# A change to a kernel

A Trainium2 kernel in raw Bass. Each change is traced through the code before it is run; then its result is given, and at the end why.

## The inputs

From the reference program:

~~~python
D_MODEL = 1024
BATCH = 1
SEQ = 1024
DEPTH = 2
DEC_BATCH = 8
DEC_SEQ = 4
PAST_LEN = 1024
PAGE_SIZE = 128
N_A = max(1, DEPTH // 2)
N_B = DEPTH - N_A
A_KDIM = 128
A_HEADS = D_MODEL // A_KDIM
A_VDIM = D_MODEL // A_HEADS
A_HK = A_HEADS * A_KDIM
A_HV = A_HEADS * A_VDIM
HGRN_CHUNK = 64
SB_HEAD_DIM = 64
SB_HEADS = D_MODEL // SB_HEAD_DIM
SB_HD = SB_HEADS * SB_HEAD_DIM
SB_BLOCK = 128
SB_BIAS_INIT = -6.0
D_FF = ((8 * D_MODEL // 3 + 255) // 256) * 256
PLE_DIM = 256
EPS = 1e-6
kernel_name = "yoco_hgrn2_stickbreaking_step"
_drawn_inputs = setup_inputs
def setup_inputs(seed: int = 0) -> dict:
    key = jax.random.key(seed)
    ks = jax.random.split(key, 32)
    n_pages = PAST_LEN // PAGE_SIZE
    n_used = DEC_BATCH * n_pages
    n_pool = n_used + n_used // 4
    f32 = jnp.float32
    def nrm(k, shape, scale=1.0):
        return jax.random.normal(k, shape, f32) * scale
    def gain(k, shape):
        return 1.0 + 0.02 * jax.random.normal(k, shape, f32)
    perm = jax.random.permutation(ks[0], n_pool).astype(jnp.int32)
    page_table = perm[:n_used].reshape(DEC_BATCH, n_pages)
    return {
        "x_prompt": nrm(ks[1], (BATCH, SEQ, D_MODEL)),
        "x_sample": nrm(ks[2], (DEC_BATCH, DEC_SEQ, D_MODEL)),
        "p_prompt": nrm(ks[3], (DEPTH, BATCH, SEQ, PLE_DIM)),
        "p_sample": nrm(ks[4], (DEPTH, DEC_BATCH, DEC_SEQ, PLE_DIM)),
        "state_hgrn": nrm(ks[5], (N_A, DEC_BATCH, A_HEADS, A_KDIM, A_VDIM), 0.3),
        "cache_k": nrm(ks[6], (n_pool, PAGE_SIZE, SB_HEADS, SB_HEAD_DIM)),
        "cache_v": nrm(ks[7], (n_pool, PAGE_SIZE, SB_HEADS, SB_HEAD_DIM)),
        "page_table": page_table,
        "a_lb": nrm(ks[8], (N_A + 1, A_HK), 0.1),
        "w_a_in": nrm(ks[9], (N_A, D_MODEL, 2 * A_HK + 2 * A_HV), D_MODEL ** -0.5),
        "g_a_onorm": gain(ks[10], (N_A, A_HV)),
        "w_a_o": nrm(ks[11], (N_A, A_HV, D_MODEL), A_HV ** -0.5),
        "g_kv": gain(ks[12], (D_MODEL,)),
        "w_kv": nrm(ks[13], (D_MODEL, 2 * SB_HD), D_MODEL ** -0.5),
        "w_b_q": nrm(ks[14], (N_B, D_MODEL, SB_HD), D_MODEL ** -0.5),
        "w_b_o": nrm(ks[15], (N_B, SB_HD, D_MODEL), SB_HD ** -0.5),
        "sb_bias": SB_BIAS_INIT + nrm(ks[24], (N_B, SB_HEADS), 0.1),
        "g_mix": gain(ks[16], (DEPTH, D_MODEL)),
        "g_ffn": gain(ks[17], (DEPTH, D_MODEL)),
        "w_ffn_in": nrm(ks[18], (DEPTH, D_MODEL, 2 * D_FF), D_MODEL ** -0.5),
        "w_ffn_out": nrm(ks[19], (DEPTH, D_FF, D_MODEL), D_FF ** -0.5),
        "g_ple": gain(ks[20], (DEPTH, D_MODEL)),
        "w_ple_in": nrm(ks[21], (DEPTH, PLE_DIM, D_MODEL), PLE_DIM ** -0.5),
        "w_ple_gate": nrm(ks[22], (DEPTH, D_MODEL, D_MODEL), D_MODEL ** -0.5),
        "g_final": gain(ks[23], (D_MODEL,)),
    }
def setup_inputs(seed=0):
    import zlib
    import numpy as np
    out = dict(_drawn_inputs(seed))
    spreads = {}
    factors = {'g_a_onorm': 5.338,
     'g_kv': 8.235,
     'sb_bias': 64.0,
     'g_mix': 2.714,
     'g_ffn': 3.393,
     'g_ple': 64.0,
     'g_final': 8.468,
     'w_b_q': 8.0,
     'w_b_o': 8.0}
    for name, (base, spread) in spreads.items():
        noise = np.random.default_rng([zlib.crc32(name.encode()), seed]).standard_normal(out[name].shape)
        drawn = base * np.exp(spread * noise) if base else spread * noise
        out[name] = __import__('jax').numpy.asarray(drawn.astype(out[name].dtype))
    for name, factor in factors.items():
        out[name] = (out[name] * factor).astype(out[name].dtype)
    return out
~~~

## The kernel

This version passes the check below. Parts that the changes do not touch are left out, as marked.

~~~python
from contextlib import ExitStack, contextmanager
from dataclasses import dataclass
import numpy as np
import concourse.bass as bass
from concourse import mybir
F32 = mybir.dt.float32
F32R = mybir.dt.float32r
BF16 = mybir.dt.bfloat16
I32 = mybir.dt.int32
ALU = mybir.AluOpType
ACT = mybir.ActivationFunctionType
AX_X = mybir.AxisListType.X
P = 128
D = 1024
KT = D // P
TP = 1024
NB, QS = 8, 4
TS = NB * QS
T = TP + TS
G = 3
GW = T // G
# ... lines 22 to 26 left out
HEADS_B = 16
PAIRS = HEADS_B // 2
HD = 64
# ... lines 30 to 32 left out
SLAB = 8 * P
TILES_A = TP // P
HALVES = (1, 2, 4, 8, 16, 32, 64)
LOW = 6
BLK = 32
READY = len(HALVES) + 2
LEVELS = len(HALVES) + 1
SUM_AFTER = (0, 3, 4)
BIG = 1e30
RING = 6
# ... lines 43 to 49 stand in the diff
N_Q = 8
N_O = 8
BEFORE = N_A + E_F + N_P + N_KV + N_Q
NSLAB = N_A + N_F + N_P + N_KV + N_Q + N_O + N_F + N_P
CHUNK = 512
# ... lines 55 to 57 left out
FULL = CHUNK // P
# ... lines 59 to 70 left out
    steps, units = [], {}
# ... lines 72 to 84 left out
        at = 16 * group + (0, 4, 8, 12)[phase]
        for n, place in enumerate((3, 4, 6, 7, 9, 10) if phase < 2 else (2, 3, 4, 5, 6, 7, 9, 10)):
            units[own[place]] = (at + n // LANES, n % LANES)
    return steps, units
ATT, HALF_AFTER = attention_steps()
# ... lines 90 to 136 left out
class Count:
    def __init__(self):
        self.n = 0
        self.off = 0
    def up(self, k=1):
        self.n += k
        return self.n + self.off
    def at(self):
        return self.n + self.off
# ... lines 146 to 155 left out
def turns(eng, reps, peel, **counts):
    for t in range(peel):
        yield t
    with eng.Fori(peel, reps) as i, looped(i - peel, reps - peel, **counts):
        yield i
def wait(eng, sem, value):
    if isinstance(value, int) and value <= 0:
        return
    eng.wait_ge(sem, value)
def yoco_step(nc, wstream, xT, pT, state, kT_cache, v_cache, table, lbT, gains, g_on, sb_bias, bias_rows,
              yT, st_prompt, st_sample, kT_out, vT_out):
    with ExitStack() as ctx:
# ... lines 168 to 170 left out
            return ctx.enter_context(nc.semaphore(name))
        h_scratch = nc.dram_tensor("h_scratch", [P, KT, T], F32, kind="Internal").ap()
        qT_scratch = nc.dram_tensor("qT_scratch", [D, T], F32, kind="Internal").ap()
        psum = ctx.enter_context(nc.psum_tensor("psum", [P, 8, 512], F32))
# ... lines 175 to 181 stand in the diff
        ah = sb("ah", [P, 2, T], F32R)
        al = sb("al", [P, 2, T], F32R)
        rstd = sb("rstd", [P, T])
        ident = sb("ident", [P, P])
        ones = sb("ones", [P, P])
        gain = sb("gain", [P, 8, KT])
# ... lines 188 to 195 left out
        WORK = 12900
        work_at = -(-nc.sbuf_base // 32) * 32
        work = sb("work", [P, WORK])
        class Carve:
            def __init__(self, place=None, size=WORK):
                self.at, self.place, self.size = 0, work if place is None else place, size
            def take(self, *shape):
                n = int(np.prod(shape))
                v = self.place[:, self.at:self.at + n]
                self.at += n
                assert self.at <= self.size, (self.at, self.size)
                if len(shape) == 2:
                    return v.rearrange("p (a b) -> p a b", a=shape[0])
                if len(shape) == 3:
                    return v.rearrange("p (a b c) -> p a b c", a=shape[0], b=shape[1])
                return v
        s_const = sem("s_const")
        landed_d = sem("landed_d")
        t_done = sem("t_done")
# ... lines 215 to 217 left out
        sx_in = sem("sx_in")
        sx_sum = sem("sx_sum")
        sx_hi = sem("sx_hi")
        sx_done = sem("sx_done")
# ... lines 222 to 227 left out
        w_ready = sem("w_ready")
        w_used = sem("w_used")
        unit_done = sem("unit_done")
        unit_free = sem("unit_free")
# ... lines 232 to 234 left out
        ssq_done = sem("ssq_done")
# ... lines 236 to 272 left out
        a_ready = sem("a_ready")
# ... lines 274 to 299 left out
        turned = sem("turned")
# ... lines 301 to 321 left out
        low = kd_flat[:, 0:2 * 2 * TILES_A * BLK].rearrange("p (a l c t) -> p a l c t", a=2, l=2, c=TILES_A)
# ... lines 323 to 327 left out
        w.at = 7184
        first_sq = [w.take(KT, GW), w.take(KT, GW)]
        first_ssq = OG[1].rearrange("p (g t) -> p g t", g=G)
        mask1 = sb("mask1", [P, P], BF16)
        lowmask = sb("lowmask", [P, LOW, BLK], BF16)
        w = Carve()
        ssq = w.take(G, GW)
# ... lines 335 to 348 stand in the diff
        sq = [sq0, sq1]
        ssq_row = ssq.rearrange("p g t -> p (g t)")
        gate_rows = [gate_s, up_s]
        wp_at = -(-nc.sbuf_base // 32) * 32
        wp = sb("wp", [P, 2, PK * P], F32R)
        zt = nc.alloc_sbuf_tensor_at("zt", [P, QUART], F32, offset=wp_at)
        w = Carve()
        weights = w.take(3 * LANES, CHUNK).rearrange("p (r e) k -> p r e k", e=LANES)
        remains = [w.take(LANES, CHUNK + 1) for _ in range(3)]
# ... lines 358 to 390 left out
        U_F1 = U_O + 4 * G + ROUNDS * (2 * 8 + KT * G) + KT * G
        U_P1 = U_F1 + KT * 6
        STORES = 3 * KT // 2
        G_MIX0, G_FFN0, G_PLE0, G_KV, G_MIX1, G_FFN1, G_PLE1, G_FIN = range(8)
        def cols(g):
            return slice(g * GW, (g + 1) * GW)
# ... lines 397 to 408 stand in the diff
            def next(self):
                self.ring += 1
                return bank[(self.ring - 1) % RING]
        def sample_out(group, e, half):
            rows = slice(half * HD, (half + 1) * HD)
            flat_bank = psum[:, :, :].rearrange("p a b -> p (a b)")
            start = (3 + e) * CHUNK
            src = flat_bank[rows, start:start + 4 * (P + 8)].rearrange("p (b x) -> p b x", b=4)[:, :, 0:P]\
                .rearrange("p b (i r) -> p i b r", i=4)[:, :, :, half * QS:(half + 1) * QS]
# ... lines 418 to 421 left out
        def split_order(late):
            first = [(g, k) for g in range(G - 1) for k in range(KT - late)]
            first += [(g, k) for k in range(KT - late, KT) for g in range(G - 1)]
            return first + [(G - 1, k) for k in range(KT)]
        def vslot(s):
            return vpg[:, s, :] if s < VRING - 1 else vlast
        block = ctx.enter_context(nc.Block())
        @block.sync
        def _(sp):
# ... lines 431 to 437 stand in the diff
                wait(sp, w_ready, made.up() - 2)
                sp.dma_start(raw[:, slot, 0:width], slab_of_stream(width)).then_inc(landed[slot], 16)
            def load_pairs(pairs):
                with sp.Fori(0, pairs) as i, looped(i, pairs, n=(n, 2), made=(made, 2)):
                    load_slab(0)
                    load_slab(1)
            def load_when(slot, ready):
# ... lines 445 to 463 stand in the diff
            load_x(0)
            load_slab(0)
            load_x(1)
# ... lines 467 to 480 left out
            def load_rows(src, j):
                n = loads.up()
                sp.dma_start(raw[:, (n - 1) % 2, :], src[j * P:(j + 1) * P, 0:TP]).then_inc(kqv_in[(n - 1) % 2], 16)
            def load_unit(u):
                wait(sp, half_used, LANES * (u - 1))
                group, n = divmod(u, 16)
                src = kT_cache if n < 8 else v_cache
                sample, half = (n % 4, 1 - n // 4) if n < 8 else ((n - 8) // 2, n % 2)
# ... lines 489 to 545 left out
        def _(pool):
            own = Count()
            def did(ins):
                ins.then_inc(s_const, 1)
                pool.wait_ge(s_const, own.up())
# ... lines 551 to 562 left out
            n, ring, made, downs, tees = Count(), Count(), Count(), Count(), Count()
# ... lines 564 to 566 left out
            def divide(src, hi, lo):
                i = made.up()
                pool.sem_inc(split_go, 1)
                nc.gpsimd.tensor_copy(hi, src).then_inc(split_hi, 1)
                pool.wait_ge(split_hi, i)
                nc.gpsimd.tensor_tensor(lo, src, flat(hi), ALU.subtract).then_inc(w_ready, 1)
            def parts(slot, hi, lo, width=SLAB):
                arrived(slot)
                divide(raw[:, slot, 0:width], hi, lo)
            def split(slot, place=None):
                i = ring.up()
                wait(pool, w_used, i - 1 if not isinstance(i, int) or i > 2 else 0)
                place = slot if place is None else place
# ... lines 580 to 584 left out
            b11, b21 = raw[:, 0, 0:QUART], raw[:, 0, QUART:SLAB]
            b12, b22 = raw[:, 1, 0:QUART], raw[:, 1, QUART:SLAB]
            def quarter(src, s, used):
                pool.wait_ge(w_used, used)
                ring.up()
                at = slice(s % 2 * QUART, (s % 2 + 1) * QUART)
                divide(src, wh[:, s // 2, at], wl[:, s // 2, at])
            def combine(out, a, b, op):
                nc.gpsimd.tensor_tensor(out, a, b, op).then_inc(t_done, 1)
# ... lines 594 to 602 stand in the diff
                arrived(1)
                pool.wait_ge(w_ready, made.at())
# ... lines 605 to 632 stand in the diff
                        split(i % 2, m % 2)
                        continue
                    if m:
                        pool.wait_ge(unit_done, unit + (2 * m + 1) * G)
                    parts(i % 2, wp[:, 0, :], wp[:, 1, :], PK * P)
# ... lines 638 to 654 left out
            pool.wait_ge(ssq_done, G)
# ... lines 656 to 700 left out
            for j in range(PAIRS):
                if j + 1 < PAIRS:
                    split_pair(j + 1)
                for out in range(PAIRS // 2 * j, PAIRS // 2 * (j + 1)):
                    part = out % (PAIRS // 2)
# ... lines 706 to 717 left out
        def _(act):
            own, sqs, nsums = Count(), Count(), Count()
            units = Count()
            def did(ins):
                ins.then_inc(aself, 1)
                act.wait_ge(aself, own.up())
# ... lines 724 to 730 left out
            def cast_x(gi, g, k):
                nc.scalar.activation(xh[:, k, cols(g)], h[:, k, cols(g)], ACT.Copy,
                                     scale=gain[:, gi, k:k + 1]).then_inc(xh_done, 1)
# ... lines 734 to 773 left out
            def mix(hd):
# ... lines 775 to 798 left out
                for n, at in enumerate((slice(0, 512), slice(512, TP), slice(TP, T))):
                    act.wait_ge(pe_o, 3 * hd + n + 1)
                    nc.scalar.activation(o[:, at], bank[5 + n][:, 0:at.stop - at.start], ACT.Copy).then_inc(o_copied, 1)
# ... lines 802 to 807 left out
                nc.scalar.activation(orst, orst, ACT.Exp, scale=-0.5).then_inc(orstd_done, 1)
# ... lines 809 to 819 left out
            gates, prods, ples = Count(), Count(), Count()
# ... lines 821 to 823 left out
                    nc.scalar.activation(gate_s[:, cols(g)], gate_s[:, cols(g)], func).then_inc(gate_act, 1)
            def hi_parts(buf):
                for g in range(G):
# ... lines 827 to 861 stand in the diff
            def hi_part(buf, g):
                nc.scalar.activation(ah[:, buf, cols(g)], up_s[:, cols(g)], ACT.Copy).then_inc(a_hi, 1)
            def strassen(buf, before):
                act.wait_ge(unit_free, before + 4)
                silu(0)
                act.wait_ge(unit_free, before + 5)
                silu(2)
                act.wait_ge(gate1_in, ones_in.up())
# ... lines 870 to 873 left out
                hi_part(buf, 0)
                act.wait_ge(unit_free, before + 8)
                hi_part(buf, 2)
# ... lines 877 to 889 stand in the diff
                    first_copied()
                    strassen(1, units.at())
                    units.up(8)
                last = KT // 2
                return units.up(last * G), [units.up(last) for g in range(G)]
            firsts = Count()
# ... lines 896 to 900 left out
            def ple_start(gi, layer, first, ready):
                act.dma_start(praw, pT[bass.ds(layer, 1), :, :, :].rearrange("o p k t -> (o p) k t")).then_inc(p_in, 16)
                act.wait_ge(unit_free, first)
                for k in range(KT // 2):
                    cast_x(gi, 0, k)
                for g in range(G):
                    act.wait_ge(unit_free, ready[g])
                    if g == G - 1:
                        act.wait_ge(p_in, 16 * ples.up())
                        nc.scalar.activation(ah[:, :, :], praw, ACT.Copy).then_inc(a_hi, 1)
# ... lines 911 to 915 left out
                for g in range(G):
                    act.wait_ge(gate_in, firsts.up())
# ... lines 918 to 1023 left out
            def copy_turned(event):
                kind, n = event
                act.wait_ge(turned, TURN[event] + 1)
                if kind == "new values":
                    out, src = vn.rearrange("p (a b) -> p a b", a=2), psum[0:TS, 3:5, :]
                elif kind == "values":
                    if n >= 2:
                        act.wait_ge(av_done, PER_PAIR * (n - 1))
                    out, src = v8[:, n % 2, :].rearrange("p (a b) -> p a b", a=2), psum[:, 3:5, :]
                elif kind == "weights" and not ATT[n].sample:
                    o = ORDINAL[n]
                    wait(act, av_done, o - 1)
                    out, src = wT[:, o % 2, :, 0:ATT[n].width], psum[:, 3:5, 0:ATT[n].width]
                elif kind == "weights" and ATT[n].part == 2:
                    out, src = nT[0:TS, :, :], psum[0:TS, 3:5, 0:P]
                else:
                    half = ATT[n].part
                    out = sT[:, FULL * half:FULL * half + FULL, :, :].rearrange("p c e r -> p e c r")
                    src = psum[:, 3:5, :].rearrange("p e (c r) -> p e c r", c=FULL)
# ... lines 1043 to 1047 left out
            for slot in range(SLOTS):
                if slot < NATT:
                    gates_of(slot, 0)
                for event in transposed_in(slot):
# ... lines 1052 to 1055 left out
                    for e in range(LANES):
                        for half in range(2):
                            at, src = sample_out(event[1], e, half)
# ... lines 1059 to 1063 left out
                if i is not None:
# ... lines 1065 to 1067 left out
                    half = ATT[i].query % 4 // 2
# ... lines 1069 to 1083 left out
        def _(dve):
            own, units = Count(), Count()
            xhs, sqs, rst = Count(), Count(), Count()
            def did(ins):
                ins.then_inc(dself, 1)
                dve.wait_ge(dself, own.up())
# ... lines 1090 to 1311 left out
            def up_and_split(buf):
                for g in range(G):
                    dve.wait_ge(unit_done, units.up())
                    nc.vector.tensor_tensor(up_s[:, cols(g)], banks.next()[:, 0:GW], rstd[:, cols(g)], ALU.mult)\
# ... lines 1316 to 1318 left out
                    nc.vector.tensor_tensor(up_s[:, cols(g)], up_s[:, cols(g)], gate_s[:, cols(g)], ALU.mult)\
                        .then_inc(a_prod, 1)
                for g in range(G):
                    dve.wait_ge(a_hi, his.up())
                    nc.vector.tensor_tensor(al[:, buf, cols(g)], up_s[:, cols(g)], flat(ah[:, buf, cols(g)]),
# ... lines 1324 to 1366 stand in the diff
                evacuated()
                dve.wait_ge(m1_copied, m1s.up())
                nc.vector.tensor_tensor(u2, u2, X2, ALU.add).then_inc(unit_free, 1)
            def by_rstd(g):
                dve.wait_ge(gate_act, gates.up())
                did(nc.vector.tensor_tensor(gate_s[:, cols(g)], gate_s[:, cols(g)], rstd[:, cols(g)], ALU.mult))
            def times_gate(g):
                nc.vector.tensor_tensor(up_s[:, cols(g)], up_s[:, cols(g)], gate_s[:, cols(g)], ALU.mult).then_inc(a_prod, 1)
            def a_rest(buf, g):
                dve.wait_ge(a_hi, his.up())
                nc.vector.tensor_tensor(al[:, buf, cols(g)], up_s[:, cols(g)], flat(ah[:, buf, cols(g)]),
                                        ALU.subtract).then_inc(a_ready, 1)
            def strassen(buf):
                dve.wait_ge(unit_free, units.at())
                evacuated()
                nc.vector.tensor_tensor(u3, u2, X3, ALU.add).then_inc(unit_free, 1)
                dve.wait_ge(unit_free, units.at())
                evacuated()
                nc.vector.tensor_tensor(up_s[:, cols(1)], u3, X4, ALU.add).then_inc(unit_free, 1)
                evacuated()
                nc.vector.tensor_tensor(gate_s[:, cols(0)], X1, rstd[:, cols(0)], ALU.mult).then_inc(unit_free, 1)
                evacuated()
                nc.vector.tensor_tensor(gate_s[:, cols(2)], GG, rstd[:, cols(2)], ALU.mult).then_inc(unit_free, 1)
                by_rstd(0)
                evacuated()
                nc.vector.tensor_tensor(gate_s[:, cols(1)], u2, X3, ALU.add).then_inc(unit_free, 1)
# ... lines 1393 to 1399 left out
                nc.vector.tensor_tensor(up_s[:, cols(0)], u2, X4, ALU.add).then_inc(unit_free, 1)
                dve.wait_ge(unit_free, units.at())
                times_gate(0)
                evacuated()
                nc.vector.tensor_tensor(up_s[:, cols(2)], GU, gate_s[:, cols(2)], ALU.mult).then_inc(unit_free, 1)
                a_rest(buf, 1)
# ... lines 1406 to 1428 stand in the diff
                half = KT // 2
                for n in range(half):
                    add_to_h(n)
                for n in range(half):
                    add_unit(half + n, 0)
                    rest_of_x(next_gi, 0, n)
                for n in range(half):
                    rest_of_x(next_gi, 0, half + n)
                    add_unit(half + n, 1)
# ... lines 1438 to 1444 left out
            def p_rest():
                dve.wait_ge(a_hi, his.up())
                nc.vector.tensor_tensor(al[:, :, :], praw, flat(ah[:, :, :]), ALU.subtract).then_inc(a_ready, 1)
            def gate_evac(n, g):
                dve.wait_ge(unit_done, units.up())
                nc.vector.tensor_tensor(gate_rows[n % 2][:, cols(g)], banks.next()[:, 0:GW], rstd[:, cols(g)], ALU.mult)\
                    .then_inc(unit_free, 1)
            def gated(n, g):
                row = gate_rows[n % 2][:, cols(g)]
                dve.wait_ge(gate_act, gates.up())
                dve.wait_ge(unit_done, units.up())
                did(nc.vector.tensor_tensor(row, row, banks.next()[:, 0:GW], ALU.mult))
                nc.vector.tensor_tensor(h[:, n, cols(g)], h[:, n, cols(g)], row, ALU.add).then_inc(unit_free, 1)
# ... lines 1458 to 1560 left out
            for slot in range(SLOTS):
                if slot < NATT:
# ... lines 1563 to 1565 left out
                    if not s.first:
# ... lines 1567 to 1570 left out
                        if s.sample:
                            dve.wait_ge(carry_done, carries.at())
                            before = carry.rearrange("p (e o) -> p e o", o=1)
                        else:
                            w = ATT[i - 1].width
                            before = remain(i - 1)[:, :, CHUNK - w:CHUNK - w + 1]
# ... lines 1577 to 1593 left out
                for event in transposed_in(slot):
                    if event[0] == "outputs":
                        dve.wait_ge(copied, TURN[event] + 1)
                        for e in range(LANES):
                            for half in range(2):
                                at, src = sample_out(event[1], e, half)
# ... lines 1600 to 1613 left out
        def _(pe):
            slabs, units, xs, norms = Count(), Count(), Count(), Count()
# ... lines 1616 to 1624 left out
            def exact(out, slot, tile, mh, ml, first, last, resumed=False):
                ws = slice(tile * P, (tile + 1) * P)
                ins = mm(out, wh[:, slot, ws], mh, start=first, stop=False, skip_group_check=resumed)
                if fresh[0]:
                    ins.then_inc(w_used, 1)
                    fresh[0] = False
                mm(out, wh[:, slot, ws], ml, start=False, stop=False, skip_group_check=resumed)
                return mm(out, wl[:, slot, ws], mh, start=False, stop=last, skip_group_check=resumed)
# ... lines 1633 to 1808 left out
            ars = Count()
            def first_units(slot):
# ... lines 1811 to 1816 left out
                pe.wait_ge(a_ready, ars.up(G))
                for n, g, b in held:
                    exact(b[:, 0:GW], slot, 2 * n + 1, ah[:, 1, cols(g)], al[:, 1, cols(g)], False, True)\
                        .then_inc(unit_done, 1)
            def pair(last):
# ... lines 1822 to 1830 left out
                        for n in range(KT // 2):
                            unit_pair(slot, n, g)
                else:
# ... lines 1834 to 1840 stand in the diff
            def four(out, s, operand, first, last, resumed=False):
                for k in range(4):
                    ins = exact(out, s // 2, s % 2 * 4 + k, operand(0, k), operand(1, k), first and k == 0, last and k == 3,
                                resumed)
                return ins
            def x_block(half, g):
# ... lines 1847 to 1852 stand in the diff
                pe.wait_ge(unit_free, before - 4)
                four(X1, 0, x_block(0, 0), True, True).then_inc(m1_done, 1)
                pe.wait_ge(unit_free, before - 3)
# ... lines 1856 to 1862 stand in the diff
                before = units.at()
                part()
                pe.wait_ge(unit_free, gu)
                four(GU, 2, x_block(0, 2), True, False)
                part()
                pe.wait_ge(unit_free, x3)
                four(X3, 3, block_of(S3), True, True).then_inc(unit_done, 1)
                part()
                pe.wait_ge(unit_free, x4)
                four(X4, 0, block_of(S1), True, True).then_inc(unit_done, 1)
                part()
                pe.wait_ge(m1_copied, firsts.up())
                four(X1, 1, x_block(1, 0), False, True, True).then_inc(unit_done, 1)
                four(GG, 1, x_block(1, 2), False, True).then_inc(unit_done, 1)
                part()
                pe.wait_ge(unit_free, before + 1)
                four(X3, 2, x_block(1, 1), False, True, True).then_inc(unit_done, 1)
# ... lines 1880 to 1916 stand in the diff
                pe.wait_ge(a_ready, ars.up(G))
                pair(True)
            def p_products(n, ready):
                pe.wait_ge(w_ready, ready)
                for g in range(G):
                    unit_start(True)
                    b = banks.next()[:, 0:GW]
# ... lines 1924 to 1929 left out
                    last.then_inc(unit_done, 1)
            def ple():
                parts = ars.up()
                first = slabs.at() + packs[0]
                for i, (kind, n) in enumerate(gate_slabs()):
# ... lines 1935 to 1937 left out
                    if n == 0:
                        pe.wait_ge(a_ready, parts)
# ... lines 1940 to 2012 left out
            def page_scores(u, e):
                group, half, b = u // 16, 1 - u % 16 // 4, u % 4
# ... lines 2015 to 2022 left out
            def page_values(u, e):
                group, n = u // 16, u % 16 - 8
                b, half = n // 2, n % 2
# ... lines 2026 to 2041 left out
            def prompt_values(i):
# ... lines 2043 to 2047 left out
                blocks = s.width // P
# ... lines 2049 to 2109 left out
    at = [0]
# ... lines 2111 to 2134 left out
    for part in (1, 0, 2, 3):
# ... lines 2136 to 2196 left out
    kp, ks = split(kk, HEADS_B, HD)
# ... lines 2198 to 2200 left out
~~~

## The check

Each version is built for the chip and then run in the instruction-level simulator with its race detector on. The run must end, and the outputs must be finite and agree with the reference within bounds. A version can fail by a data race, a semaphore race, a deadlock, NaN or inf, wrong values, a read of memory that it has not written, or a refusal by the build. The simulator fills memory that was never written with NaN and refuses most reads of bytes that still belong to an earlier tile. The race detector takes semaphore waits and drains, with what follows from them, as order. Queue order serves between TensorE's matmuls and transposes, except in the row-tile case below; on another engine it does not order a compute instruction's write after an earlier compute instruction's read, whatever the distance. It also counts as data races, when nothing orders them, two engines on one PSUM bank and 32-partition quadrant, reads included; two matmuls from different row tiles of one tiling mode into one bank and quadrant; and two Pool instructions in which different Q7 cores both read or both write the same 16 partitions, the cores being counted from each operand's start partition. A wait on an engine's compute instruction covers its earlier compute instructions. Most reads of SBUF or PSUM bytes last written under another tensor's name are refused, padding included.

## Change 1, to the kernel above

~~~diff
--- before.py
+++ after.py
@@ -43,7 +43,7 @@
 N_A = HEADS_A * 4 + HEADS_A // 2 * 2
 N_F = FT * 3
 ROUNDS = FT // 2 - 1
-E_F = 4 + ROUNDS * 18 + 2
+E_F = 4 + ROUNDS * 20 + 2
 QUART = 4 * P
 N_P = KT * 2
 N_KV = 16
@@ -175,7 +175,9 @@
         bank = [psum[:, i, :] for i in range(8)]
         h = sb("h", [P, KT, T])
         xh = sb("xh", [P, KT, T], F32R)
+        xl_at = -(-nc.sbuf_base // 32) * 32
         xl = sb("xl", [P, KT, T], F32R)
+        xt = nc.alloc_sbuf_tensor_at("xt", [P, KT, T], F32, offset=xl_at)
         raw = sb("raw", [P, 2, SLAB])
         wh = sb("wh", [P, 2, SLAB], F32R)
         wl = sb("wl", [P, 2, SLAB], F32R)
@@ -335,14 +337,13 @@
         gate_s = w.take(T)
         up_s = w.take(T)
         raw_d = w.take(SLAB)
-        w.at -= SLAB
-        second = w.take(G, GW)
+        w.at = -(-w.at // 8) * 8
+        sums_of_x = work[:, w.at:w.at + 3 * 2 * 4 * GW].rearrange("p (s h k c) -> p s h k c", s=3, h=2, k=4)
         sx = nc.alloc_sbuf_tensor_at("sx", [P, 3, 2, 4, GW], F32R, offset=work_at + 4 * w.at)
         sq0 = w.take(KT, GW)
         w.at = WORK - PK * T - KT * GW
         both = w.take(KT * GW)
         praw = w.take(PK, T)
-        temps = [[ssq[:, i, :] for i in range(G)], [second[:, i, :] for i in range(G)]]
         u2, u3 = ssq[:, 0, :], ssq[:, 1, :]
         sq1 = both.rearrange("p (k t) -> p k t", k=KT)
         stage = both[:, 0:2 * T].rearrange("p (s t) -> p s t", s=2)
@@ -397,12 +398,16 @@
         def flat(ap):
             return ap.bitcast(F32)
         X1, GG, X2, X3, X4, GU = (bank[i][:, 0:GW] for i in (3, 4, 5, 0, 1, 2))
-        DOWN = (X3, X4, GU, bank[6][:, 0:GW], bank[7][:, 0:GW])
+        DOWN = (bank[6][:, 0:GW], bank[7][:, 0:GW], X3, X4, GU)
         S1, S2, S3, S4 = range(4)
         def s_block(s, part, k):
             if s == S4:
                 return (xh, xl)[part][:, k, cols(1)]
             return sx[:, s, part, k, :]
+        def s_sum(s, k):
+            if s == S4:
+                return xt[:, k, cols(1)]
+            return sums_of_x[:, s, 1, k, :]
         class Banks:
             def __init__(self):
                 self.ring = G
@@ -431,7 +436,7 @@
             def load_x(g):
                 sp.dma_start(h[:, :, cols(g)], xT.rearrange("(k p) t -> p k t", p=P)[:, :, cols(g)])\
                     .then_inc(s_xload[g], 16)
-            n, made, layers = Count(), Count(), Count()
+            n, made, tees = Count(), Count(), Count()
             def slab_of_stream(width=SLAB):
                 return wstream[bass.ds(n.up() - 1, 1), :, 0:width].rearrange("o p c -> (o p) c")
             def load_slab(slot, width=SLAB):
@@ -445,19 +450,18 @@
                 sp.wait_ge(w_ready, ready)
                 sp.dma_start(raw[:, slot, :], slab_of_stream()).then_inc(landed[slot], 16)
             def load_rounds():
-                layer = layers.up()
-                for i in turns(sp, ROUNDS, 1, n=(n, 6), made=(made, 18)):
-                    before = made.at()
-                    load_when(0, before - 1)
+                for i in turns(sp, ROUNDS, 1, n=(n, 6), made=(made, 20), tees=(tees, 8)):
+                    before, turned = made.at(), tees.at()
+                    wait(sp, t_done, turned)
+                    load_when(0, before - 2 if not isinstance(i, int) else before - 1)
                     load_when(1, before)
-                    if isinstance(i, int):
-                        sp.wait_ge(sx_done, 16 * layer - 4)
                     sp.dma_start(raw_d, slab_of_stream()).then_inc(landed_d, 16)
-                    sp.wait_ge(w_ready, before + 3)
+                    sp.wait_ge(w_ready, before + 4)
                     sp.dma_start(raw_d, slab_of_stream()).then_inc(landed_d, 16)
-                    load_when(0, before + 8)
-                    load_when(1, before + 10)
-                    made.up(18)
+                    load_when(0, before + 10)
+                    load_when(1, before + 12)
+                    made.up(20)
+                    tees.up(8)
             def load_gates():
                 for i, (kind, m) in enumerate(gate_slabs()):
                     load_slab(i % 2, SLAB if kind == "gate" else PK * P)
@@ -594,9 +598,8 @@
                 pool.wait_ge(t_done, tees.up())
             def split_down(place, used):
                 pool.wait_ge(landed_d, 16 * downs.up())
-                pool.wait_ge(w_used, used)
-                ring.up()
-                divide(raw_d, wh[:, place, :], wl[:, place, :])
+                for half in range(2):
+                    quarter(raw_d[:, half * QUART:(half + 1) * QUART], 2 * place + half, used[half])
             def quarters_first(u0, u1):
                 arrived(0)
                 quarter(b11, 0, u0)
@@ -605,28 +608,32 @@
                 combine(b11, b12, b11, ALU.subtract)
                 combine(zt[:, :], b11, b22, ALU.subtract)
                 quarter(zt[:, :], 1, u1)
+            def last_sum():
                 pool.wait_ge(w_ready, made.at())
                 combine(zt[:, :], b21, zt[:, :], ALU.add)
-            def quarters_rest(used):
-                quarter(b12, 2, used[0])
+            def quarters_rest(e, summed):
+                quarter(b12, 2, e - 3)
                 pool.wait_ge(w_ready, made.at())
                 combine(b12, b22, b12, ALU.subtract)
-                quarter(b12, 3, used[1])
-                quarter(b11, 0, used[2])
-                quarter(b21, 1, used[3])
-                quarter(zt[:, :], 2, used[4])
-                quarter(b22, 3, used[5])
+                quarter(b12, 3, e - 2)
+                quarter(b11, 0, e - 1)
+                quarter(b21, 1, e)
+                if not summed:
+                    last_sum()
+                quarter(zt[:, :], 2, e + 1)
+                quarter(b22, 3, e + 2)
             def split_rounds():
-                for i in turns(pool, ROUNDS, 1, n=(n, 4), ring=(ring, 18), made=(made, 18), downs=(downs, 2),
+                for i in turns(pool, ROUNDS, 1, n=(n, 4), ring=(ring, 20), made=(made, 20), downs=(downs, 2),
                                tees=(tees, 8)):
-                    before = ring.at()
+                    e = ring.at()
                     first = isinstance(i, int)
-                    quarters_first(before if first else before - 2, before if first else before - 1)
-                    split_down(1, before + 1)
-                    split_down(0, before + 3)
-                    quarters_rest([before + u for u in (4, 4, 5, 5, 6, 7)])
-                    quarters_first(before + 8, before + 9)
-                    quarters_rest([before + u for u in range(10, 16)])
+                    quarters_first(e if first else e - 2, e if first else e - 1)
+                    split_down(1, (e + 1, e + 1) if first else (e, e + 1))
+                    last_sum()
+                    split_down(0, (e + 2, e + 3))
+                    quarters_rest(e + 7, True)
+                    quarters_first(e + 10, e + 11)
+                    quarters_rest(e + 15, False)
             def split_gates(unit):
                 for i, (kind, m) in enumerate(gate_slabs()):
                     if kind == "gate":
@@ -827,35 +834,24 @@
                     act.wait_ge(a_prod, prods.up())
                     nc.scalar.activation(ah[:, buf, cols(g)], up_s[:, cols(g)], ACT.Copy).then_inc(a_hi, 1)
                 units.up(G)
-            sums, copies, ones_in, blocks = Count(), Count(), Count(), Count()
+            sums, copies, ones_in = Count(), Count(), Count()
+            def s_input(gi, s, k):
+                nc.scalar.activation(s_sum(s, k), h[:, k, cols(1)], ACT.Copy, scale=gain[:, gi, k:k + 1]).then_inc(sx_in, 1)
             def s_inputs(gi, k):
-                e = temps[k % 2][0]
-                if k >= 2:
-                    act.wait_ge(sx_done, blocks.at() + 3 * (k - 1))
-                nc.scalar.activation(e, h[:, k, cols(1)], ACT.Copy, scale=gain[:, gi, k:k + 1]).then_inc(sx_in, 1)
-            def s_hi(s, k, src):
+                s_input(gi, S1, k)
+                s_input(gi, S3, k)
+            def s_hi(s, k):
                 act.wait_ge(sx_sum, sums.up())
-                nc.scalar.activation(s_block(s, 0, k), src, ACT.Copy).then_inc(sx_hi, 1)
-            def s_hi_parts(k):
-                e, f, d = temps[k % 2]
-                for s, src in ((S1, f), (S3, e), (S2, d)):
-                    s_hi(s, k, src)
-            def s_blocks(gi):
-                act.wait_ge(ssq_done, sqs.at())
-                s_inputs(gi, 0)
-                s_inputs(gi, 1)
-                for k in range(4):
-                    s_hi_parts(k)
-                    if k < 2:
-                        s_inputs(gi, k + 2)
+                nc.scalar.activation(s_block(s, 0, k), s_sum(s, k), ACT.Copy).then_inc(sx_hi, 1)
+            def s_blocks(gi, ks):
+                for k in ks:
+                    for s in (S1, S2, S3):
+                        s_hi(s, k)
             def s_last_block():
                 for k in range(4):
-                    s_hi(S4, k, temps[0][k % G])
-                blocks.up(16)
-            def first_copied(first=False):
+                    s_hi(S4, k)
+            def first_copied():
                 act.wait_ge(m1_done, copies.up())
-                if first:
-                    act.wait_ge(sx_done, blocks.at())
                 nc.scalar.activation(u2, X1, ACT.Copy).then_inc(m1_copied, 1)
             def silu(g):
                 nc.scalar.activation(gate_s[:, cols(g)], gate_s[:, cols(g)], ACT.Silu).then_inc(gate_act, 1)
@@ -877,13 +873,18 @@
             def ffn(gi, ready):
                 norm(gi, ready)
                 gate_groups(ACT.Silu)
+                act.wait_ge(ssq_done, sqs.at())
+                for k in range(4):
+                    s_inputs(gi, k)
                 hi_parts(0)
-                s_blocks(gi)
+                s_blocks(gi, (0, 1))
                 gate_groups(ACT.Silu)
+                s_blocks(gi, (2, 3))
                 hi_parts(1)
-                s_last_block()
                 for i in turns(act, ROUNDS, 1, un=(units, 40), pr=(prods, 4), cp=(copies, 2), oi=(ones_in, 2)):
-                    first_copied(isinstance(i, int))
+                    first_copied()
+                    if isinstance(i, int):
+                        s_last_block()
                     units.up(KT * G)
                     strassen(0, units.at())
                     units.up(8)
@@ -1324,43 +1325,28 @@
                                             ALU.subtract).then_inc(a_ready, 1)
                 dve.wait_ge(a_ready, his.at())
             e_in, sums, blocks, m1s, ones_in = Count(), Count(), Count(), Count(), Count()
-            def s_sums(gi, k):
-                e, f, d = temps[k % 2]
-                low, high = gain[:, gi, k:k + 1], gain[:, gi, k + 4:k + 5]
-                dve.wait_ge(sx_in, e_in.up())
-                nc.vector.scalar_tensor_tensor(f, h[:, k + 4, cols(1)], high, e, ALU.mult, ALU.add).then_inc(sx_sum, 1)
-                dve.wait_ge(sx_sum, sums.up())
-                nc.vector.scalar_tensor_tensor(e, h[:, k, cols(0)], low, e, ALU.mult, ALU.subtract).then_inc(sx_sum, 1)
-                nc.vector.scalar_tensor_tensor(d, h[:, k, cols(0)], low, f, ALU.mult, ALU.subtract).then_inc(sx_sum, 1)
-                sums.up(2)
-            def s_rest(s, k, src):
+            def s_rest(s, k):
                 dve.wait_ge(sx_hi, blocks.up())
-                nc.vector.tensor_tensor(s_block(s, 1, k), src, flat(s_block(s, 0, k)), ALU.subtract).then_inc(sx_done, 1)
-            def s_rests(k):
-                e, f, d = temps[k % 2]
-                for s, src in ((S1, f), (S3, e), (S2, d)):
-                    s_rest(s, k, src)
-            def s_blocks(gi):
-                s_sums(gi, 0)
-                s_sums(gi, 1)
-                for k in range(4):
-                    s_rests(k)
-                    if k < 2:
-                        s_sums(gi, k + 2)
-            def s_last_block(gi):
-                done = blocks.at()
-                dve.wait_ge(sx_done, done)
-                for k in range(4):
-                    t = temps[0][k % G]
-                    if k == G:
-                        s_rest(S4, 0, temps[0][0])
-                        dve.wait_ge(sx_done, done + 1)
-                    did(nc.vector.tensor_tensor(t, flat(s_block(S2, 0, k)), flat(s_block(S2, 1, k)), ALU.add))
-                    nc.vector.scalar_tensor_tensor(t, h[:, k + 4, cols(0)], gain[:, gi, k + 4:k + 5], t, ALU.mult,
-                                                   ALU.add).then_inc(sx_sum, 1)
-                    sums.up()
-                for k in range(1, 4):
-                    s_rest(S4, k, temps[0][k % G])
+                nc.vector.tensor_tensor(s_block(s, 1, k), s_sum(s, k), flat(s_block(s, 0, k)), ALU.subtract).then_inc(sx_done, 1)
+            def s_blocks(gi, ks):
+                for k in ks:
+                    low, high = gain[:, gi, k:k + 1], gain[:, gi, k + 4:k + 5]
+                    s1, s2, s3 = (s_sum(s, k) for s in (S1, S2, S3))
+                    dve.wait_ge(sx_in, e_in.up(2))
+                    nc.vector.scalar_tensor_tensor(s1, h[:, k + 4, cols(1)], high, s1, ALU.mult, ALU.add).then_inc(sx_sum, 1)
+                    dve.wait_ge(sx_sum, sums.up())
+                    nc.vector.scalar_tensor_tensor(s2, h[:, k, cols(0)], low, s1, ALU.mult, ALU.subtract).then_inc(sx_sum, 1)
+                    nc.vector.scalar_tensor_tensor(s3, h[:, k, cols(0)], low, s3, ALU.mult, ALU.subtract).then_inc(sx_sum, 1)
+                    sums.up(2)
+                for k in ks:
+                    for s in (S1, S2, S3):
+                        s_rest(s, k)
+            def s_last_sum(k):
+                t = s_sum(S4, k)
+                did(nc.vector.tensor_tensor(t, s_sum(S2, k), flat(s_block(S2, 0, k)), ALU.add))
+                did(nc.vector.tensor_tensor(t, t, flat(xh[:, k + 4, cols(0)]), ALU.add))
+                nc.vector.tensor_tensor(t, t, flat(xl[:, k + 4, cols(0)]), ALU.add).then_inc(sx_sum, 1)
+                sums.up()
             def evacuated():
                 dve.wait_ge(unit_done, units.up())
             def with_first():
@@ -1406,23 +1392,28 @@
                 a_rest(buf, 0)
                 a_rest(buf, 2)
                 dve.wait_ge(a_ready, his.at())
-            def add_down():
+            def add_down(first):
                 for u in range(KT * G):
                     n, g = u // G, u % G
                     evacuated()
-                    nc.vector.tensor_tensor(h[:, n, cols(g)], h[:, n, cols(g)], DOWN[u % 5], ALU.add)\
-                        .then_inc(unit_free, 1)
+                    nc.vector.tensor_tensor(h[:, n, cols(g)], h[:, n, cols(g)], DOWN[u % 5], ALU.add)                        .then_inc(unit_free, 1)
+                    if first and u % 5 == 2 and u < 20:
+                        s_last_sum(u // 5)
+                    elif first and u % 5 == 1 and u > 5:
+                        s_rest(S4, u // 5 - 1)
             def ffn(next_gi, gi):
                 evac(gate_s)
                 up_and_split(0)
-                s_blocks(gi)
+                s_blocks(gi, (0, 1))
                 evac(gate_s)
+                s_blocks(gi, (2, 3))
                 up_and_split(1)
-                s_last_block(gi)
                 for i in turns(dve, ROUNDS, 1, un=(units, 40), ga=(gates, 6), hi=(his, 6), ms=(m1s, 2),
                                ow=(own, 6)):
                     with_first()
-                    add_down()
+                    if isinstance(i, int):
+                        dve.wait_ge(sx_done, blocks.at())
+                    add_down(isinstance(i, int))
                     strassen(0)
                     with_first()
                     strassen(1)
@@ -1834,7 +1825,7 @@
                     for n in range(KT // 2):
                         for g in range(G):
                             unit_pair(slot, n, g)
-            firsts, blocks = Count(), Count()
+            firsts, layers = Count(), Count()
             def part():
                 pe.wait_ge(w_ready, slabs.up() + packs[0])
                 fresh[0] = True
@@ -1847,6 +1838,8 @@
                 return lambda part, k: (xh, xl)[part][:, 4 * half + k, cols(g)]
             def block_of(s):
                 return lambda part, k: s_block(s, part, k)
+            def blocks_done(n):
+                pe.wait_ge(sx_done, 16 * layers.at() - 16 + n)
             def strassen_start(first=False):
                 before = units.at()
                 part()
@@ -1856,7 +1849,7 @@
                 four(GG, 0, x_block(0, 2), True, False)
                 part()
                 if first:
-                    pe.wait_ge(sx_done, blocks.at() + 12)
+                    blocks_done(12)
                 four(X2, 1, block_of(S2), True, True).then_inc(unit_done, 1)
                 units.up()
             def strassen_rest(x3, x4, gu, first=False):
@@ -1880,37 +1873,44 @@
                 part()
                 pe.wait_ge(unit_free, before + 2)
                 if first:
-                    pe.wait_ge(sx_done, blocks.up(16))
+                    blocks_done(16)
                 four(X4, 3, block_of(S4), False, True, True).then_inc(unit_done, 1)
                 four(GU, 3, x_block(1, 2), False, True).then_inc(unit_done, 1)
                 units.up(7)
             def down_pair():
-                before = units.at()
-                for d in range(2):
-                    part()
-                    for n in range(KT // 2):
-                        for g in range(G):
-                            u = KT // 2 * G * d + G * n + g
-                            if u < G:
-                                pe.wait_ge(unit_free, before - 3 + u)
-                            elif u >= 5:
-                                pe.wait_ge(unit_free, before + u - 4)
-                            exact(DOWN[u % 5], 1 - d, 2 * n, ah[:, 0, cols(g)], al[:, 0, cols(g)], True, False)
-                            exact(DOWN[u % 5], 1 - d, 2 * n + 1, ah[:, 1, cols(g)], al[:, 1, cols(g)], False, True)\
-                                .then_inc(unit_done, 1)
+                before, parts = units.at(), ars.at()
+                pe.wait_ge(a_ready, parts + G)
+                part()
+                for u in range(5):
+                    if u >= 2:
+                        pe.wait_ge(unit_free, before - 5 + u)
+                    g = u % G
+                    exact(DOWN[u], 1, u // G * 2, ah[:, 0, cols(g)], al[:, 0, cols(g)], True, False)
+                pe.wait_ge(a_ready, ars.up(2 * G))
+                for u in range(5):
+                    g = u % G
+                    exact(DOWN[u], 1, u // G * 2 + 1, ah[:, 1, cols(g)], al[:, 1, cols(g)], False, True)                        .then_inc(unit_done, 1)
+                for u in range(5, KT * G):
+                    n, g = u // G, u % G
+                    if n % 2 == 0 and g == 0:
+                        part()
+                    pe.wait_ge(unit_free, before + u - 4)
+                    place, tile = 1 - n // 4, n % 4 * 2
+                    exact(DOWN[u % 5], place, tile, ah[:, 0, cols(g)], al[:, 0, cols(g)], True, False)
+                    exact(DOWN[u % 5], place, tile + 1, ah[:, 1, cols(g)], al[:, 1, cols(g)], False, True)                        .then_inc(unit_done, 1)
                 units.up(KT * G)
             def ffn():
+                layers.up()
                 product_x(True, whole)
                 product_x(sums=True)
                 product_x()
                 product_x()
-                for i in turns(pe, ROUNDS, 1, sl=(slabs, 18), un=(units, 40), ar=(ars, 6), fi=(firsts, 2)):
+                for i in turns(pe, ROUNDS, 1, sl=(slabs, 20), un=(units, 40), ar=(ars, 6), fi=(firsts, 2)):
                     first = isinstance(i, int)
                     strassen_start(first)
-                    pe.wait_ge(a_ready, ars.up(6))
                     down_pair()
                     end = units.at()
-                    strassen_rest(end - 3, end - 2, end - 1, first)
+                    strassen_rest(end - 1, end, end - 4, first)
                     end = units.at()
                     strassen_start()
                     strassen_rest(end - 2, end - 1, end)
~~~

### Trace

1. The hunks in order.
   - `E_F`: 18 → 20 splits a round.
   - `xt`: F32 tensor at the bytes of `xl`.
   - `work`: `second` and `temps` go. `sums_of_x` is a `work` view at the bytes of `sx`.
   - `DOWN`: reordered to banks 6, 7, 0, 1, 2. `s_sum` names the in-place F32 sums.
   - sync: `load_rounds` uses 20 splits, 8 `t_done`, no `sx_done` wait.
   - Pool: `split_down` by halves, `last_sum` apart, new `w_used` thresholds.
   - ScalarE: `s_input`, `s_hi`, `s_blocks(gi, ks)`; `s_last_block` moves into round 0; waits on `sx_done` go.
   - VectorE: `s_rest` in place, `s_blocks` by pairs of k, `s_last_sum` inside `add_down`.
   - PE: `blocks_done`, `down_pair` with five first halves held, new `unit_free` arguments.

2. Splits per round. `quarters_first` gives 2, `split_down` 2 + 2, `quarters_rest` 6, then 2 + 6: 20. Combines: 2 + 1 + 1 for each of two sets: 8. PE parts: 2 + 6 per Strassen product, twice, plus parts at u = 0, 6, 12, 18: 16 + 4 = 20. All three agree with the strides.

3. Weight reuse. With e the ring at the start, the first-matmul count e + p + 1 shows part p finished. `split_down(0, (e + 2, e + 3))` overwrites parts 1 and 2. `quarters_rest(e + 7, True)` gives e+4, e+5, e+6, e+7, e+8, e+9. These cover down parts 3, 4, 5, 6 (places 1, 1, 0, 0) and then parts 7 and 8. `split_down(1, ...)` after the first trip takes e and e+1 for the previous round's parts 19 and 20. These close.

4. Loads. Slot 0 of the next round waits for `before - 2`, the split of `b21`, with `wait(sp, t_done, turned)` for the combines. `load_when(0, before + 10)` follows the second-to-last pair of the first set: 6 + 4 = 10 is `b21`. The earlier `last_sum` is covered by a later Pool completion. `raw_d` is reloaded at `before + 4`, after both halves of the first down slab. Closed.

5. Space. `ssq`, `gate_s` and `up_s` take 1056 each and `raw_d` 1024, so `w.at` is 4192, a multiple of 8. `sx` takes 3·2·4·352 = 8448 and ends at 12640, below 12900. `raw_d` no longer overlaps any temporary, so its dropped `sx_done` wait has no partner left in those bytes.

6. Down banks. The first waits are `before - 5 + u` for u = 2, 3, 4, giving before-3, -2, -1 for X3, X4, GU as before. From u = 5, `before + u - 4` frees unit u-5. At the end X3 was last used by u = 22 (end-1), X4 by u = 23 (end), GU by u = 19 (end-4). `strassen_rest(end - 1, end, end - 4, first)` matches. The users of banks 6 and 7 before round 0 are in left-out lines.

7. The VectorE `s_blocks(gi, (0, 1))`, first call of a layer, counting from 0.
   - k = 0: wait `sx_in` ≥ 2; S1 sum → `sx_sum` 1; wait ≥ 1; S2 sum, reading `s1`, → 2; S3 sum → 3.
   - k = 1: wait `sx_in` ≥ 4; S1 sum → 4; wait ≥ 4; S2 sum, reading `s1` of k = 1, → 5; S3 sum → 6.
   - Then `s_rest(S1, 0)`, `(S2, 0)`, `(S3, 0)`, `(S1, 1)` and so on, waiting for `sx_hi` ≥ 1, 2, 3, 4.
   `s_rest` writes `s_block(s, 1, k)`, which is `sx[:, s, 1, k, :]`. `s_sum` is `sums_of_x[:, s, 1, k, :]`. The two are the same bytes, since `sx` is placed at `work_at + 4 * w.at`.

8. Is the read of `s1` by the S2 sum ordered before the write over `s1` by `s_rest(S1, k)`?
   - k = 0: the wait `sx_sum` ≥ 4 comes between. It covers earlier VectorE instructions, the S2 sum of k = 0 among them. This one closes.
   - k = 1: the write waits for `sx_hi` ≥ 4. ScalarE raises that from `s_hi(S1, 1)`, after `act.wait_ge(sx_sum, sums.up())` at 4. The reader of `s1` raises `sx_sum` to 5. The waits between, `sx_hi` ≥ 1, 2, 3, follow `sx_sum` ≥ 1, 2, 3 and prove even less. ScalarE's wait for 5 belongs to `s_hi(S2, 1)`, whose `sx_hi` is 5 and is not waited for before this write.
   No wait reaches the S2 sum of k = 1. Both instructions are on VectorE, where the check takes no order from the queue for a write after an earlier read. The Trainium skill's VectorE page says that the DRAIN between Vector ops is not a data-visibility fence; it states no completion guarantee that replaces a wait here. The pair is an unordered read and write of `sx[:, S1, 1, 1, :]`. The same happens for k = 3 in `s_blocks(gi, (2, 3))`. The old code kept `f` in a temporary and wrote the rest elsewhere, and `sx_done` guarded reuse.

9. Other in-place pairs. The S3 sum reads and writes `s3`, and its only earlier writer is ScalarE, covered by `sx_in`. `s_rest(S2, 1)` waits for `sx_hi` 5, hence `sx_sum` 5, its producer. `s_rest(S3, 1)` waits for 6. No other instruction reads S2 or S3 sums before these. Only S1 has a second reader.

10. Names. `s_last_sum` reads `s_sum(S2, k)`, a view of `work`, after `s_rest(S2, k)` has written those bytes as `sx`. That is a read of bytes last written under another tensor's name, which the check refuses. `flat(s_block(S2, 0, k))` beside it uses the right name. For S4, `xt` is written, read by ScalarE and by `s_rest`, and then `xl` is written before PE reads it, so that one closes. This second fault is met first at u = 2 of `add_down` in round 0, well after step 8's pair.

11. Deadlock check on the last block. `s_last_sum` runs at u = 2, 7, 12, 17 and `s_rest(S4, ·)` at u = 6, 11, 16, 21 for k = 0 to 3. ScalarE reaches `s_last_block` after `first_copied`, which needs only PE's first product. PE asks for 16 only in the later X4 part. No cycle is visible.

12. Weighing. Two faults stand. The unordered overwrite of the S1 sum for k = 1 follows from the wait graph, whatever the timing, and occurs before the rounds start. The read of S2 under the name `work` comes later, in round 0. The forecast is a data race on VectorE between the S2 sum's read of `s1` and `s_rest(S1, 1)`, with a refused read as the next candidate.

Verdict before the run: it fails with a data race (chance of passing: 4 in 100).

### Result

The version read memory that it had not written, or went out of bounds.

~~~text
RuntimeError: Attempt to read data for sbuf tensor work (id: 27) accessed memory that's potentially conflicting with
  - sx_50 (line 342, 
~~~

## Trying a fix

Step 10 found it: the refused read is likely `s_sum(S2, k)` in `s_last_sum`, named `work` (id 27); the conflicting `sx_50`, line 342, is the later name. The message is cut after that line number. Step 8's unordered overwrite of `s1` is mended too.

~~~diff
--- before.py
+++ after.py
@@ -1339,4 +1339,5 @@
                     nc.vector.scalar_tensor_tensor(s3, h[:, k, cols(0)], low, s3, ALU.mult, ALU.subtract).then_inc(sx_sum, 1)
                     sums.up(2)
+                dve.wait_ge(sx_sum, sums.at())
                 for k in ks:
                     for s in (S1, S2, S3):
@@ -1344,5 +1345,5 @@
             def s_last_sum(k):
                 t = s_sum(S4, k)
-                did(nc.vector.tensor_tensor(t, s_sum(S2, k), flat(s_block(S2, 0, k)), ALU.add))
+                did(nc.vector.tensor_tensor(t, flat(s_block(S2, 1, k)), flat(s_block(S2, 0, k)), ALU.add))
                 did(nc.vector.tensor_tensor(t, t, flat(xh[:, k + 4, cols(0)]), ALU.add))
                 nc.vector.tensor_tensor(t, t, flat(xl[:, k + 4, cols(0)]), ALU.add).then_inc(sx_sum, 1)
~~~

The S2 remainder is now read as `sx`, its last writer's name, after `sx_done` reached `blocks.at()`; high part plus remainder is the old sum. The added wait for all sums of the pair, 6 in the first call, covers the S2 sum before `s1` is overwritten, and VectorE itself raises that count, so no cycle arises. Banks 6 and 7 rest on left-out users, and the in-place read under two names in `s_rest` remains a smaller risk. Chance of passing: 76 in 100.

The patched version passed the check.

The pass bears out the naming fault: the other edit is a wait and renames nothing. The edit in `s_last_sum` reads the same bytes in the same sum, so it only quiets the name check. The wait adds order between the sums of a pair of k and its rests. The patched version was not run on a chip.

## Why change 1 failed

The deciding rule is the check's own: most reads of SBUF or PSUM bytes must use the name under which the bytes were last written. Before the change each rest was written apart from its source in `temps`, and the S4 sum read both parts of S2 through `s_block`. The value was already right: `s_sum(S2, k)` held the remainder by then. By the code, a chip would compute the same sum under either name.

The trace in hindsight. Step 10 had the fault that the run reported, but step 12 ranked it below step 8's pair. For that pair the printed waits leave a gap: `sx_hi` ≥ 4 rests on `sx_sum` ≥ 4, while the reader raises it to 5. Yet the failing run reported no race, and the patched version mended both places at once, so the runs do not confirm the pair as a fault that the check reports.

Step 8 quoted the Trainium skill's VectorE page correctly, but the hazard measured there is a read after a write on the same engine. Step 8's pair is a write after an earlier read.

Step 9 said that no other instruction reads the S2 or S3 sums before their rests. ScalarE's `s_hi` reads both; the `sx_hi` waits in `s_rest` order those reads before the overwrites, so no fault follows.

Step 10 did not ask what the refused read would return. `flat(s_block(S2, 0, k))` as the other operand shows that the bytes were meant to hold the remainder. A read under one name after a plain write under another was the firmer finding, and `s_rest` beside `s_last_sum` showed it before the run.

To carry over. When a change lets two tensor names share bytes, as with a result written in place over its source, follow every later read of those bytes and check that it uses the last writer's name. Then check separately whether the value read is the intended one, which tells a naming refusal from wrong arithmetic.
